# A change to a kernel

A Trainium2 kernel in raw Bass. Each change is traced through the code before it is run; then its result is given, and at the end why.

## The inputs

From the reference program:

~~~python
D_MODEL = 1024
BATCH = 1
SEQ = 512
DEPTH = 2
ROPE_THETA = 500000.0
NORM_EPS = 1e-6
Q_BLOCK = 128
NEG_INF = -1e30
MLA_HEADS = 8
MLA_Q_RANK = 256
MLA_KV_RANK = 128
MLA_NOPE_DIM = 64
MLA_ROPE_DIM = 32
MLA_V_DIM = 64
MLA_QK_DIM = MLA_NOPE_DIM + MLA_ROPE_DIM
NSA_HEADS = 8
NSA_KV_HEADS = 2
NSA_GROUP = NSA_HEADS // NSA_KV_HEADS
NSA_HEAD_DIM = 64
NSA_ROT_DIM = NSA_HEAD_DIM // 4
NSA_BRANCHES = 3
CMP_LEN = 32
CMP_STRIDE = 16
CMP_HIDDEN = 128
SLC_LEN = 64
SLC_TOPK = 16
WINDOW = 512
FORCE_SCORE = 1e6
D_MIX = MLA_HEADS * MLA_V_DIM + NSA_HEADS * NSA_HEAD_DIM
D_FF = 2816
CONV_WIDTH = 3
IN_SPLITS = (MLA_Q_RANK, MLA_KV_RANK, MLA_ROPE_DIM, NSA_HEADS * NSA_HEAD_DIM,
             NSA_BRANCHES * 2 * NSA_KV_HEADS * NSA_HEAD_DIM, NSA_HEADS * NSA_BRANCHES)
IN_COLS = sum(IN_SPLITS)
SPLIT_POINTS = tuple(int(v) for v in np.cumsum(IN_SPLITS)[:-1])
kernel_name = 'hybrid_mla_nsa_convffn'
_drawn_inputs = setup_inputs
def setup_inputs(seed: int = 0) -> dict:
    key = jax.random.key(seed)
    ks = jax.random.split(key, 20)
    def nrm(k, shape, scale):
        return jax.random.normal(k, shape, jnp.float32) * scale
    return {
        'x': nrm(ks[0], (BATCH, SEQ, D_MODEL), 1.0),
        'attn_norm': 1.0 + nrm(ks[1], (DEPTH, D_MODEL), 0.02),
        'w_in': nrm(ks[2], (DEPTH, D_MODEL, IN_COLS), D_MODEL ** -0.5),
        'mla_q_norm': 1.0 + nrm(ks[3], (DEPTH, MLA_Q_RANK), 0.02),
        'mla_kv_norm': 1.0 + nrm(ks[4], (DEPTH, MLA_KV_RANK), 0.02),
        'mla_w_uq': nrm(ks[5], (DEPTH, MLA_Q_RANK, MLA_HEADS * MLA_QK_DIM), MLA_Q_RANK ** -0.5),
        'mla_w_ukv': nrm(ks[6], (DEPTH, MLA_KV_RANK, MLA_HEADS * (MLA_NOPE_DIM + MLA_V_DIM)), MLA_KV_RANK ** -0.5),
        'nsa_gate_bias': nrm(ks[7], (DEPTH, NSA_HEADS * NSA_BRANCHES), 0.02),
        'nsa_cmp_pos': nrm(ks[8], (DEPTH, 2, CMP_LEN, NSA_HEAD_DIM), 0.1),
        'nsa_cmp_w1': nrm(ks[9], (DEPTH, 2, CMP_LEN * NSA_HEAD_DIM, CMP_HIDDEN), (CMP_LEN * NSA_HEAD_DIM) ** -0.5),
        'nsa_cmp_b1': nrm(ks[10], (DEPTH, 2, CMP_HIDDEN), 0.02),
        'nsa_cmp_w2': nrm(ks[11], (DEPTH, 2, CMP_HIDDEN, NSA_HEAD_DIM), CMP_HIDDEN ** -0.5),
        'w_out': nrm(ks[12], (DEPTH, D_MIX, D_MODEL), D_MIX ** -0.5),
        'ffn_norm': 1.0 + nrm(ks[13], (DEPTH, D_MODEL), 0.02),
        'ffn_w_up': nrm(ks[14], (DEPTH, D_MODEL, 2 * D_FF), D_MODEL ** -0.5),
        'ffn_conv_w': nrm(ks[15], (DEPTH, CONV_WIDTH, 2 * D_FF), CONV_WIDTH ** -0.5),
        'ffn_conv_b': nrm(ks[16], (DEPTH, 2 * D_FF), 0.02),
        'ffn_w_down': nrm(ks[17], (DEPTH, D_FF, D_MODEL), D_FF ** -0.5),
        'final_norm': 1.0 + nrm(ks[18], (D_MODEL,), 0.02),
    }
def setup_inputs(seed=0):
    import zlib
    import numpy as np
    out = dict(_drawn_inputs(seed))
    spreads = {}
    factors = {'attn_norm': 6.397,
     'mla_q_norm': 8.0,
     'mla_kv_norm': 8.0,
     'nsa_gate_bias': 8.0,
     'nsa_cmp_b1': 8.0,
     'ffn_conv_b': 2.718,
     'final_norm': 8.37,
     'ffn_norm': 3.126}
    for name, (base, spread) in spreads.items():
        noise = np.random.default_rng([zlib.crc32(name.encode()), seed]).standard_normal(out[name].shape)
        drawn = base * np.exp(spread * noise) if base else spread * noise
        out[name] = __import__('jax').numpy.asarray(drawn.astype(out[name].dtype))
    for name, factor in factors.items():
        out[name] = (out[name] * factor).astype(out[name].dtype)
    return out
~~~

## The kernel

This version passes the check below. Parts that the changes do not touch are left out, as marked.

~~~python
from contextlib import ExitStack
import numpy as np
import concourse.bass as bass
from concourse import mybir
F32 = mybir.dt.float32
F32R = mybir.dt.float32r
BF16 = mybir.dt.bfloat16
ALU = mybir.AluOpType
ACT = mybir.ActivationFunctionType
AX = mybir.AxisListType.X
P = 128
D = 1024
S = 512
L = 2
T = S // P
KD = D // P
# ... lines 17 to 19 left out
H = 8
QR, KVR, ROPE, NOPE, VD = 256, 128, 32, 64, 64
QK = NOPE + ROPE
HD = 64
ROT = HD // 4
G = 2
BR = 3
GROUP = H // G
CLEN, CSTRIDE, CHID = 32, 16, 128
NC = (S - CLEN) // CSTRIDE + 1
NCP = NC + 1
# ... lines 31 to 35 left out
COL_GATE = COL_KV + BR * 2 * G * HD
# ... lines 37 to 40 left out
MT = CLEN * HD // P
LAT = 3
KP_LAST = (1, 2, 3, 0)
CMP_COLS = 2 * NCP
# ... lines 45 to 55 stand in the diff
C_END = C_B1 + 2
SLOTS = 4
POS_WIN = 2
POS_UKV = POS_WIN + CH * KD // 2
POS_UQ = POS_UKV + 1
POS_CMP = POS_UQ + 2
POS_WOUT = -(-(POS_CMP + 4) // SLOTS) * SLOTS
POS_UP = POS_WOUT + KD
# ... lines 64 to 67 left out
assert POS_WOUT % SLOTS == 0 and POS_UP % SLOTS == 0 and POS_DOWN % SLOTS == 0
RAW_POS = [p for p in range(POS_WIN, POS_END) if not POS_CMP + 4 <= p < POS_WOUT]
# ... lines 70 to 72 left out
CMP_POS = list(range(POS_CMP, POS_CMP + 4))
LOADS_PER_SLOT = [sum(p % SLOTS == s for p in RAW_POS) for s in range(SLOTS)]
ITEMS = [("c", 0), ("c", 1), ("k", 0), ("q", 0), ("q", 1), ("q", 2), ("q", 3), ("k", 1)]
NI = len(ITEMS)
# ... lines 77 to 83 stand in the diff
    "hi_done": len(SPLIT_POS), "lo_done": len(SPLIT_POS), "split_used": len(USED_POS), "cmp_used": 4,
    "win_acc": CH * (T - 1), "pj_act": CH * T // 2, "pj_dve": CH * T // 2,
    "lat_sq": 1, "lat_ready": 1, "kpe_ready": 1, "lat_tp": 4, "cols_tp": 1, "lat_hi": 4,
    "lat_lo": 3, "kpe_lo": 1, "cols_ready": 1,
    "q_roped": 1, "k_roped": 1, "gate_in": 1, "gate_exp": 1, "gates_ready": 1,
    "v_acc": T, "v_ready": T, "qk_acc": 3 * H // 2, "qf_done": H, "qh_done": H, "kh_done": H // 2, "q_ready": H,
    "kl_done": H // 2,
    "sc_done": U, "max_done": U, "exp_done": U, "p_done": U, "t_done": U, "pt_done": U, "pv_done": U // 2,
# ... lines 92 to 100 left out
def at(s, l, n):
    return l * PER_LAYER[s.name] + (n + CREDIT.get(s.name, 0))
# ... lines 103 to 149 left out
def hybrid_layers(nc, a, out):
    with ExitStack() as ctx:
# ... lines 152 to 160 left out
        ht_hi = sb("ht_hi", [P, KD, S], F32R)
        ht_lo = sb("ht_lo", [P, KD, S], F32R)
# ... lines 163 to 168 left out
        ident_b = sb("ident_b", [P, P], BF16)
        causal = sb("causal", [P, P])
        causal_b = sb("causal_b", [P, P], BF16)
# ... lines 172 to 191 left out
        gate_e = sb("gate_e", [P, T, H * BR])
        gates = sb("gates", [P, T, H * BR])
        hid = sb("hid", [P, 2, G, NCP])
        hid_b = sb("hid_b", [P, 2])
        v_cmp = sb("v_cmp", [P, G, HD])
# ... lines 197 to 202 left out
        qs = sb("qs", [P, 8, S], F32R, attn)
        ks = sb("ks", [P, 8, S], F32R, attn)
        vm = sb("vm", [P, T, H * VD], F32, attn)
# ... lines 206 to 218 left out
        kc_hi, kc_lo = [b[:, :, P - NCP:P] for b in (kcz_hi, kcz_lo)]
# ... lines 220 to 222 left out
        scp = vm[:, 0:2, :].rearrange("p a (t h c) -> p (a t) h c", t=T // 2, h=H)
# ... lines 224 to 230 left out
        ps = ctx.enter_context(nc.psum_tensor("ps", [P, 8, S], F32))
# ... lines 232 to 240 left out
        lo_done = sem("lo_done")
# ... lines 242 to 257 left out
        gate_in = sem("gate_in")
        gate_exp = sem("gate_exp")
# ... lines 260 to 266 left out
        q_ready = sem("q_ready")
        kl_done = sem("kl_done")
        sc_done = sem("sc_done")
        max_done = sem("max_done")
        exp_done = sem("exp_done")
        p_done = sem("p_done")
        t_done = sem("t_done")
        pt_done = sem("pt_done")
# ... lines 275 to 279 left out
        k_twice = sem("k_twice")
        it_dve = sem("it_dve")
# ... lines 282 to 290 left out
        kch_done = sem("kch_done")
        kvc_ready = sem("kvc_ready")
        cs_acc = sem("cs_acc")
        cs_out = sem("cs_out")
        cs_back = sem("cs_back")
        cs_in = sem("cs_in")
        cs_max = sem("cs_max")
        cs_sub = sem("cs_sub")
        cs_exp = sem("cs_exp")
# ... lines 300 to 302 left out
        pct_ready = sem("pct_ready")
# ... lines 304 to 320 left out
        act_chain = ctx.enter_context(nc.semaphore("act_chain"))
# ... lines 322 to 388 left out
        def split(l, pos, turn=0):
            return at(lo_done, l, nth(SPLIT_POS, pos) + turn)
        def used(l, pos, turn=0):
# ... lines 392 to 406 left out
        def split_hi(act, l, pos, turn=0, turns=0):
# ... lines 408 to 411 left out
            else:
                act.wait_ge(split_used, at(split_used, l, back * len(USED_POS) + nth(USED_POS, prev) + turn))
# ... lines 414 to 416 left out
        def split_lo(dve, l, pos, turn=0):
            dve.wait_ge(hi_done, at(hi_done, l, nth(SPLIT_POS, pos) + turn))
# ... lines 419 to 421 left out
            last.then_inc(lo_done, 1)
# ... lines 423 to 425 left out
        def unit(u):
            i, n = ORDER[u % T], u // T
            if u < U_MLA:
                return i, n, 0
            n -= U_MLA // T
            return i, H // 2 + n // 2, n % 2
        def pt_half(u):
            return pts[(u // 2) % 2]
        def half_blocks(u):
            return max(unit(u)[0], unit(u - 1)[0]) + 1
        def pair_done(pair):
# ... lines 437 to 446 stand in the diff
            tt = nc.gpsimd.tensor_tensor
            def rotate(t, v, heads):
                c = rope[:, t, 0:ROT].unsqueeze(1).broadcast_to([P, heads, ROT])
                s = rope[:, t, ROT:2 * ROT].rearrange("p (a b) -> p a b", a=2).unsqueeze(1)\
                    .broadcast_to([P, heads, 2, ROT // 2])
                m0, m1 = tmp_pool[:, 0, 0:heads, :], tmp_pool[:, 1, 0:heads, :]
                tt(m0, v, c, ALU.mult)
                swapped = v.rearrange("p h (a b) -> p h a b", a=2)[:, :, ::-1, :]
                tt(m1.rearrange("p h (a b) -> p h a b", a=2), swapped, s, ALU.mult).then_inc(pool_chain, 1)
                pool.wait_ge(pool_chain, ch.next())
                return tt(v, m0, m1, ALU.add)
            with pool.Fori(0, L) as l:
# ... lines 459 to 461 left out
                pool.dma_start(norm_g[:, :], a["attn_norm"][bass.ds(l, 1), :].broadcast_to([P, D])).then_inc(g_loaded, 16)
# ... lines 463 to 481 left out
                tt(gate_e[:, :, :], proj[:, :, COL_GATE:COLS],
                   gate_b[:, :].unsqueeze(1).broadcast_to([P, T, H * BR]), ALU.add).then_inc(gate_in, 1)
# ... lines 484 to 501 left out
                tt(gelu_t, hid_flat, hid_flat, ALU.mult).then_inc(pool_chain, 1)
# ... lines 503 to 506 left out
                tt(gelu_t, gelu_t, hid_flat, ALU.mult).then_inc(pool_chain, 1)
# ... lines 508 to 515 left out
                def twice(g):
                    pool.wait_ge(it_dve, at(it_dve, l, ITEMS.index(("k", g)) + 1))
# ... lines 518 to 522 left out
                    last.then_inc(k_twice, 1)
                twice(0)
                pool.wait_ge(k_twice, at(k_twice, l, 1))
                pool.wait_ge(cs_max, at(cs_max, l, 1))
                tt(sc3, sc3, wide(0), ALU.subtract).then_inc(cs_sub, 1)
                pool.wait_ge(cs_factor, at(cs_factor, l, 1))
                tt(sc3, sc3, wide(1), ALU.mult).then_inc(pc_done, 1)
# ... lines 530 to 539 left out
        def _(act):
# ... lines 541 to 544 left out
            activate = nc.scalar.activation
            def norm_stats(l, w, t):
                act.wait_ge(x_done, at(x_done, l, w * T + t + 1))
                activate(ps[:, 2 * t:2 * t + 2, :], x[:, t, :].rearrange("p (a n) -> p a n", a=2), ACT.Square,
                                 scale=D ** -0.5, accum_out=ms[:, t:t + 1]).then_inc(act_chain, 1)
                act.wait_ge(act_chain, ch.next())
                activate(sd[:, t:t + 1], ms[:, t:t + 1], ACT.Sqrt, bias=eps[:, :]).then_inc(sd_done, 1)
# ... lines 552 to 558 left out
            with act.Fori(0, L) as l:
# ... lines 560 to 591 left out
                activate(lat_sd[:, :], lat_ms[:, :], ACT.Sqrt, bias=eps[:, :]).then_inc(lat_sq, 1)
# ... lines 593 to 598 left out
                for n in range(3):
                    act.wait_ge(lat_tp, at(lat_tp, l, n + 1))
                    activate(ht_hi[:, LAT + n, :], ps[:, n, :], ACT.Copy).then_inc(lat_hi, 1)
# ... lines 602 to 607 left out
                def q_hi(n):
                    act.wait_ge(qf_done, at(qf_done, l, n + 1))
                    activate(qs[:, 2 * (n % 4), :], qf[:, :], ACT.Copy).then_inc(qh_done, 1)
                def k_hi(pair, bank):
                    act.wait_ge(qk_acc, at(qk_acc, l, 3 * pair + 2))
                    for e in range(2):
                        last = activate(ks[0:NOPE, 4 * (pair % 2) + 2 * e, :], ps[e * NOPE:(e + 1) * NOPE, bank, :], ACT.Copy)
                    last.then_inc(kh_done, 1)
                q_hi(0)
# ... lines 617 to 623 stand in the diff
                    n = (unit(u)[0] + 1) * P
                    act.wait_ge(max_done, at(max_done, l, u + 1))
                    if u >= 3:
                        act.wait_ge(t_done, at(t_done, l, u - 2))
                    sc = score_banks(u)
                    for s in range(2):
                        last = activate(probs[:, u % 3, s, 0:n], sc[:, s, :], ACT.Exp,
                                        bias=nmax[:, u % 4, s:s + 1], accum_out=rsum[:, u % 4, s:s + 1])
                    last.then_inc(exp_done, 1)
                def evac_pt(u):
                    n = (unit(u)[0] + 1) * P
                    act.wait_ge(t_done, at(t_done, l, u + 1))
# ... lines 636 to 642 stand in the diff
                    activate(ht_hi[:, pair, :], ps[:, bank, :], ACT.Copy).then_inc(oh_done, 1)
                def item_hi(n):
                    kind, i = ITEMS[n]
                    act.wait_ge(it_tp, at(it_tp, l, n + 1))
                    for e in range(2):
                        own = halves(e)[0]
                        if kind == "k":
                            ins = activate(ks[own, 2 * (2 * i + e), :], ps[own, 7, :], ACT.Copy)
                        elif kind == "q":
                            ins = activate(qs[own, 2 * i + e, :], ps[own, 7, :], ACT.Copy, scale=HD ** -0.5)
                        else:
                            tok = ps[own, 7, :].rearrange("p (c m two) -> p two m c", two=2, m=MT // 2)
                            for part in range(2):
                                ins = activate(kst[i][0:HD, part * MT // 2:(part + 1) * MT // 2, e * NC:(e + 1) * NC],
# ... lines 657 to 681 stand in the diff
                        kv = HID_STEP.index(s)
                        act.wait_ge(cmp_used, at(cmp_used, l, 2 * kv + 2))
                        activate(hid_rows[:, kv, :], ps[0:CMP_COLS, 7, 0:CHID], ACT.Copy).then_inc(hid_out, 1)
                    if s == HIDT_STEP + 1:
                        act.wait_ge(gelu_in, at(gelu_in, l, 1))
                        activate(gelu_t, gelu_t, ACT.Exp, scale=-2.0 * (2.0 / np.pi) ** 0.5).then_inc(gelu_exp, 1)
                    if s == KVC_STEP:
                        act.wait_ge(kvc_acc, at(kvc_acc, l, 1))
                        act.wait_ge(kcz_ready, at(kcz_ready, l, 1))
                        activate(kc_hi[:, :, :], ps[:, 7, S - G * NCP:S].rearrange("p (g c) -> p g c", g=G), ACT.Copy)\
                            .then_inc(kch_done, 1)
                    if s in CS_STEP:
# ... lines 694 to 706 stand in the diff
                    split_hi(act, l, POS_WOUT + k)
                norm_stats(l, 1, 0)
                norm_stats(l, 1, 1)
# ... lines 710 to 719 left out
                def up_tail(f, fl, pos_turn):
# ... lines 721 to 727 left out
                    activate(silu[:, fl, :], conv[:, fl, 0, :], ACT.Silu).then_inc(silu_done, 1)
# ... lines 729 to 734 left out
                def g_split_hi(k, n, turn=0):
                    act.wait_ge(g_done, at(g_done, l, min(n + 1, FT) + turn))
                    if n >= 2:
                        act.wait_ge(split_used, used(l, POS_DOWN + n - 2, turn))
# ... lines 739 to 758 left out
            for t in range(T):
                act.wait_ge(x_done, at(x_done, L, t + 1))
                ins = activate(ps[:, 2 * t:2 * t + 2, :], x[:, t, :].rearrange("p (a n) -> p a n", a=2), ACT.Square,
                               scale=D ** -0.5, accum_out=ms[:, t:t + 1])
                ins.then_inc(act_chain, 1)
                act.wait_ge(act_chain, L * ch.per_layer + t + 1)
                activate(sd[:, t:t + 1], ms[:, t:t + 1], ACT.Sqrt, bias=eps[:, :]).then_inc(sd_done, 1)
        @block.vector
        def _(dve):
            ch = Steps(0)
            v = nc.vector
            tt, stt = v.tensor_tensor, v.scalar_tensor_tensor
            ch.per_layer = 2 * T + 3 + U_MLA + 2 * U_NSA + 6 + FT
            dve.sem_inc(lo_done, CREDIT["lo_done"])
# ... lines 773 to 777 left out
            v.tensor_copy(ident_b[:, :], ident[:, :]).then_inc(const_ready, 1)
# ... lines 779 to 806 left out
            with dve.Fori(0, L) as l:
# ... lines 808 to 880 left out
                def q_rows(n, bank):
                    dve.wait_ge(qk_acc, at(qk_acc, l, 3 * (n // 2) + (1, 3)[n % 2]))
                    if n >= 1:
                        dve.wait_ge(q_ready, at(q_ready, l, n))
                    tt(qf[:, :], ps[:, bank, :], table[:, :], ALU.mult).then_inc(qf_done, 1)
                def q_lo(n):
                    dve.wait_ge(qh_done, at(qh_done, l, n + 1))
                    i = 2 * (n % 4)
                    tt(qs[:, i + 1, :], qf[:, :], qs[:, i, :].bitcast(F32), ALU.subtract).then_inc(q_ready, 1)
                def k_lo(pair, bank):
                    dve.wait_ge(kh_done, at(kh_done, l, pair + 1))
                    for e in range(2):
                        c = 4 * (pair % 2) + 2 * e
                        last = tt(ks[0:NOPE, c + 1, :], ps[e * NOPE:(e + 1) * NOPE, bank, :], ks[0:NOPE, c, :].bitcast(F32),
                                  ALU.subtract)
                    last.then_inc(kl_done, 1)
# ... lines 897 to 901 left out
                def row_max(u):
                    n = (unit(u)[0] + 1) * P
                    dve.wait_ge(sc_done, at(sc_done, l, u + 1))
                    v.tensor_reduce(nmax[:, u % 4, :], score_banks(u), AX, ALU.max, negate=True)\
                        .then_inc(max_done, 1)
                def scale_probs(u):
                    n = (unit(u)[0] + 1) * P
                    dve.wait_ge(exp_done, at(exp_done, l, u + 1))
                    v.reciprocal(rinv[:, u % 4, :], rsum[:, u % 4, :]).then_inc(dve_chain, 1)
                    dve.wait_ge(dve_chain, ch.next())
                    r = rinv
                    if u >= U_MLA:
                        i, pair, branch = unit(u)
                        c = BR * 2 * (pair - H // 2) + 1 + branch
                        tt(rgate[:, u % 4, :], rinv[:, u % 4, :], gates[:, i, c:c + BR + 1:BR],
                           ALU.mult).then_inc(dve_chain, 1)
                        dve.wait_ge(dve_chain, ch.next())
                        r = rgate
                    for s in range(2):
                        last = v.tensor_scalar(probs[:, u % 3, s, 0:n], probs[:, u % 3, s, 0:n],
                                               r[:, u % 4, s:s + 1], None, ALU.mult)
                    last.then_inc(p_done, 1)
                def out_lo(pair, bank):
                    dve.wait_ge(oh_done, at(oh_done, l, pair + 1))
                    tt(ht_lo[:, pair, :], ps[:, bank, :], ht_hi[:, pair, :].bitcast(F32), ALU.subtract)\
                        .then_inc(ol_done, 1)
                def item_lo(n):
                    kind, i = ITEMS[n]
                    dve.wait_ge(it_act, at(it_act, l, n + 1))
                    for e in range(2):
                        own, other = halves(e)
                        if kind == "k":
                            c = 2 * (2 * i + e)
                            ins = tt(ks[own, c + 1, :], ps[own, 7, :], ks[own, c, :].bitcast(F32), ALU.subtract)
                        elif kind == "q":
                            ins = stt(out=qs[other, 2 * i + e, :], in0=ps[own, 7, :], scalar=HD ** -0.5,
                                      in1=qs[own, 2 * i + e, :].bitcast(F32), op0=ALU.mult, op1=ALU.subtract)
                        else:
                            tok = ps[own, 7, :].rearrange("p (c m two) -> p two m c", two=2, m=MT // 2)
                            for part in range(2):
                                ins = v.tensor_copy(kst[i][HD:P, part * MT // 2:(part + 1) * MT // 2,
                                                           e * NC:(e + 1) * NC], tok[:, 1, :, part:part + NC])
                    ins.then_inc(it_dve, 1)
                def cs_mask(b):
                    t2 = slice(b * T // 2, (b + 1) * T // 2)
                    dve.wait_ge(cs_back, at(cs_back, l, b + 1))
                    tt(scp[:, t2, :, :], ps[:, 7, :].rearrange("p (t h c) -> p t h c", t=T // 2, h=H),
                       cmask[:, t2, :].unsqueeze(2).broadcast_to([P, T // 2, H, NCP]), ALU.add).then_inc(cs_in, 1)
# ... lines 950 to 952 left out
                def cs_scale():
                    dve.wait_ge(cs_exp, at(cs_exp, l, 1))
# ... lines 955 to 957 left out
                    dve.wait_ge(dve_chain, ch.next())
                    tt(cstat[:, 0, :, :], cstat[:, 2, :, :], gates[:, :, 0:H * BR:BR], ALU.mult).then_inc(dve_chain, 1)
                    dve.wait_ge(dve_chain, ch.next())
# ... lines 961 to 971 stand in the diff
                        dve.wait_ge(dve_chain, ch.next())
                        for kv in range(2):
                            c = kv * CMP_COLS
                            last = v.tensor_scalar(hid[:, kv, :, 0:NC],
# ... lines 976 to 1004 stand in the diff
                        cs_scale()
                    if s == 3:
                        dve.wait_ge(gate_exp, at(gate_exp, l, 1))
# ... lines 1008 to 1018 stand in the diff
                    split_lo(dve, l, POS_WOUT + k)
                add_x(l, 1, 0)
                norm_rows(l, 1, 0)
# ... lines 1022 to 1035 left out
                def up_tail(f, fl, turn):
                    for tap in (1, 0):
                        for uv in range(2):
                            if tap == 1:
                                dve.wait_ge(t0_done, at(t0_done, l, turn + 2 * fl + uv + 1))
# ... lines 1041 to 1048 left out
                    dve.wait_ge(silu_done, at(silu_done, l, turn // 2 + fl + 1))
                    dve.wait_ge(conv_done, at(conv_done, l, turn // 2 + fl + 1))
# ... lines 1051 to 1059 left out
                def g_split_lo(k, n, turn=0):
                    dve.wait_ge(gh_done, at(gh_done, l, n + 1 + turn))
                    tt(g_lo[:, n % 2, :].unsqueeze(1), g_all[:, bass.ds(k, 1), :],
                       g_hi[:, n % 2, :].unsqueeze(1).bitcast(F32), ALU.subtract).then_inc(gl_done, 1)
# ... lines 1064 to 1086 left out
        def _(pe):
            mm = nc.tensor.matmul
# ... lines 1089 to 1102 left out
            with pe.Fori(0, L) as l:
# ... lines 1104 to 1124 left out
                def win_piece(c, n):
                    pos = POS_WIN + c * KD // 2 + n
                    kp = KP_LAST[n] if c == CH - 1 else n
                    pe.wait_ge(lo_done, split(l, pos))
                    w = [wslot(b, pos, [2, CW]) for b in (w_hi, w_lo)]
                    for kk in range(2):
                        k = 2 * kp + kk
                        first, final = n + kk == 0, n == KD // 2 - 1 and kk == 1
# ... lines 1133 to 1184 left out
                def keys(pair, bank):
                    c = slice(2 * pair * NOPE, 2 * (pair + 1) * NOPE)
                    mm3(ps[:, bank, :], [w[:, c] for w in ukv], lat(0, every), True, True).then_inc(qk_acc, 1)
                pe.wait_ge(lo_done, split(l, POS_UQ + 1))
                pe.wait_ge(lat_lo, at(lat_lo, l, 3))
                pe.wait_ge(kpe_lo, at(kpe_lo, l, 1))
                queries(0, 0)
# ... lines 1192 to 1198 stand in the diff
                def scores(u):
# ... lines 1200 to 1207 stand in the diff
                            c = 4 * (pair % 2) + 2 * s
                            mm3(sc[:, s, :], [qs[:, c, qt], qs[:, c + 1, qt]], [ks[:, c, 0:n], ks[:, c + 1, 0:n]],
                                True, False)
# ... lines 1211 to 1233 stand in the diff
                    _, pair, branch = unit(u)
                    n, q0 = half_blocks(u), (half_blocks(u) - 2) * P
                    pe.wait_ge(pt_done, at(pt_done, l, u + 1))
                    r = pair - H // 2
                    bank = 6 if r < 0 else 6 + r % 2
                    first = u % T == 1 and branch == 0
                    if first and pair > 0:
                        if r >= 2:
                            pe.wait_ge(ol_done, at(ol_done, l, pair - 1))
                        elif r == 1:
                            pe.wait_ge(pct_ready, at(pct_ready, l, G))
                        else:
                            pe.wait_ge(ol_done, at(ol_done, l, pair))
                    closing = r >= 0 and branch == 1 and u % T == T - 1
                    def compressed(hh, stop):
                        m, g = NCP * (hh % GROUP), hh // GROUP
                        return mm(ps[64 * (hh % 2):64 * (hh % 2) + HD, bank, :], v_cmp[m:m + NCP, g, :],
# ... lines 1251 to 1257 stand in the diff
                        q = P if b == n - 1 else 0
                        for s in range(2):
                            if r < 0:
                                v = vm[:, b, (2 * pair + s) * VD:(2 * pair + s + 1) * VD]
                            else:
                                c = COL_KV + (branch + 1) * 2 * G * HD + G * HD + r // 2 * HD
                                v = proj[:, b, c:c + HD]
                            last = mm(ps[64 * s:64 * s + VD, bank, q0 + q:q0 + 2 * P], v, pt_half(u)[:, s, b, q:2 * P],
                                      start=b == 0 and (first or r < 0),
                                      stop=b == n - 1 and (r < 0 or (closing and s == 0)))
                    if closing:
                        last = compressed(2 * r + 1, True)
                    last.then_inc(pv_done, 1)
                def item(n):
                    kind, i = ITEMS[n]
                    if n >= 1:
                        pe.wait_ge(it_act, at(it_act, l, n))
                        pe.wait_ge(it_dve, at(it_dve, l, n))
# ... lines 1276 to 1296 left out
                def project_out(t, slot_w, lhs, start, stop):
                    tk = slice(t * P, (t + 1) * P)
                    for hf in range(2):
                        last = mm3(ps[:, 2 * t + hf, :], [lhs[0][:, tk], lhs[1][:, tk]],
                                   [b[:, slot_w, hf * HALF:(hf + 1) * HALF] for b in (w_hi, w_lo)], start, stop)
                    return last
                def scores_back(b):
                    for t in range(2 * b, 2 * b + 2):
                        for g in range(G):
                            c = (t % 2) * G * P + g * P
# ... lines 1307 to 1330 stand in the diff
                            pe.wait_ge(v_ready, at(v_ready, l, 1))
                        elif s % T == 0:
                            pe.wait_ge(qf_done, at(qf_done, l, 2 * pair))
                        elif s % T == 1:
                            pe.wait_ge(qf_done, at(qf_done, l, 2 * pair + 1))
                        else:
                            pe.wait_ge(kl_done, at(kl_done, l, pair + 1))
                        if s - 1 in ITEM_STEP:
                            pe.wait_ge(it_dve, at(it_dve, l, ITEM_STEP.index(s - 1) + 1))
                        if s - 1 in HID_STEP:
# ... lines 1341 to 1357 stand in the diff
                            pe.wait_ge(qf_done, at(qf_done, l, min(s // 2 + 3, H)))
                    if s == ITEM_STEP[0]:
                        pe.wait_ge(q_roped, at(q_roped, l, 1))
                        pe.wait_ge(k_roped, at(k_roped, l, 1))
                    if s in ITEM_STEP:
                        n = ITEM_STEP.index(s)
                        if n == 2:
                            pe.wait_ge(kvc_ready, at(kvc_ready, l, 1))
                        if n == NI - 1:
                            pe.wait_ge(cs_in, at(cs_in, l, 2))
                        if s - 1 in CS_STEP:
                            pe.wait_ge(cs_out, at(cs_out, l, CS_STEP.index(s - 1) + 1))
                        item(n)
                    if s in HID_STEP:
                        if s == HID_STEP[0]:
                            pe.wait_ge(it_act, at(it_act, l, 2))
                            pe.wait_ge(it_dve, at(it_dve, l, 2))
# ... lines 1375 to 1397 left out
                    if s in CS_STEP:
                        g = CS_STEP.index(s)
                        n = sum(t < s for t in ITEM_STEP)
                        pe.wait_ge(it_dve, at(it_dve, l, n))
                        pe.wait_ge(kvc_ready, at(kvc_ready, l, 1))
# ... lines 1403 to 1408 left out
                    if s in BACK_STEP:
                        b = BACK_STEP.index(s)
                        if b == 0:
                            pe.wait_ge(cs_out, at(cs_out, l, G))
# ... lines 1413 to 1415 left out
                    if s in PC_STEP:
                        g = PC_STEP.index(s)
                        if g == 0:
                            pe.wait_ge(it_dve, at(it_dve, l, NI))
                            pe.wait_ge(pc_done, at(pc_done, l, 1))
                        else:
                            pe.wait_ge(pct_ready, at(pct_ready, l, g))
                        for t in range(T):
# ... lines 1424 to 1429 stand in the diff
                        if k == 0 and t == T - 1:
                            pe.wait_ge(ol_done, at(ol_done, l, H))
                        last = project_out(t, k % SLOTS, [ht_hi[:, k, :], ht_lo[:, k, :]], k == 0, False)
                    last.then_inc(split_used, 1)
                for t in range(T):
                    for k in range(KD - SLOTS, KD):
                        if t == 0:
                            pe.wait_ge(lo_done, split(l, POS_WOUT + k))
# ... lines 1438 to 1451 left out
                pe.wait_ge(lo_done, split(l, POS_UP))
# ... lines 1453 to 1455 left out
                pe.wait_ge(lo_done, split(l, POS_UP + 1))
# ... lines 1457 to 1459 left out
                up_half(POS_UP, 0, 0, slice(two, S)).then_inc(split_used, 1)
                up_half(POS_UP + 1, 1, 0, slice(three, S)).then_inc(split_used, 1)
                for uv in range(2):
                    pe.wait_ge(lo_done, split(l, POS_UP + 2 + uv))
                    up_half(POS_UP + 2 + uv, 4 + uv, 0).then_inc(split_used, 1)
                with pe.Fori(0, FT // 2 - 1) as j:
                    for e in range(2):
                        pe.wait_ge(g_done, at(g_done, l, e + 1 + 2 * j))
                        for uv in range(2):
                            pos = POS_UP + SLOTS + 2 * e + uv
                            pe.wait_ge(lo_done, split(l, pos, SLOTS * j))
                            up_half(pos, 4 * e + uv, SLOTS * j).then_inc(split_used, 1)
                g_pair = [[g_hi[:, slot, :], g_lo[:, slot, :]] for slot in range(2)]
                def down_ready(n, turn=0):
                    pe.wait_ge(lo_done, split(l, POS_DOWN + n, turn))
                    pe.wait_ge(gl_done, at(gl_done, l, n + 1 + turn))
# ... lines 1476 to 1521 left out
~~~

## The check

Each version is built for the chip and then run in the instruction-level simulator with its race detector on. The run must end, and the outputs must be finite and agree with the reference within bounds. A version can fail by a data race, a semaphore race, a deadlock, NaN or inf, wrong values, a read of memory that it has not written, or a refusal by the build. The simulator fills memory that was never written with NaN and refuses most reads of bytes that still belong to an earlier tile.

## Change 1, to the kernel above

~~~diff
--- before.py
+++ after.py
@@ -45,11 +45,9 @@
 U_MLA = (H // 2) * T
 U_NSA = (H // 2) * 2 * T
 U = U_MLA + U_NSA
-LAG = 4
+LAG = 5
+T_LAG = 3
 ORDER = (2, 3, 0, 1)
-PT_FIRST_MLA = (0, 2)
-VALUES_FIRST = (4, 6)
-PT_FIRST_NSA = (0, 1, 2)
 C_TAP, C_CB = 0, TAPS * 2 * FT
 C_POS = C_CB + 2 * FT
 C_B1 = C_POS + 2 * MT
@@ -77,7 +75,8 @@
 QK_STEPS = U_MLA - T
 ITEM_STEP = [3, 5, 12, 13, 14, 16, 17, 23]
 HID_STEP, HIDT_STEP, KVC_STEP = [6, 7], 8, 11
-CS_STEP, BACK_STEP, CS_MAX_STEP, CS_SCALE_STEP, PC_STEP = [15, 18], [19, 20], 21, 23, [25, 26]
+CS_STEP, BACK_STEP, CS_MAX_STEP, CS_SCALE_STEP, PC_STEP = [15, 18], [21, 22], 23, 25, [27, 28]
+V_ORDER = (3, 1, 0, 2)
 PER_LAYER = {
     "x_done": 2 * T, "sd_done": 2 * T, "hn_done": 2 * T, "tp_done": 4 * T, "hh_done": 4 * T,
     "hl_done": 4 * T,
@@ -437,10 +436,11 @@
             n = pair + 1 if pair < H // 2 else H // 2 + 2 * (pair - H // 2 + 1)
             return n * T // 2
         def score_banks(u):
-            n = (unit(u)[0] + 1) * P
-            if u >= U_MLA and 2 * n <= S:
-                return ps[:, 2 * (u % 2), 0:2 * n].rearrange("p (a n) -> p a n", a=2)
-            return ps[:, 2 * (u % 2):2 * (u % 2) + 2, 0:n]
+            i = unit(u)[0]
+            n = (i + 1) * P
+            if i < 2:
+                return ps[:, 5 - i, 0:2 * n].rearrange("p (a n) -> p a n", a=2)
+            return ps[:, 6 - 2 * i:8 - 2 * i, 0:n]
         @block.gpsimd
         def _(pool):
             ch = Steps(2 * (T + T * BR) + 3)
@@ -617,7 +617,7 @@
                 k_hi(0, 1)
                 q_hi(1)
                 for n in range(T):
-                    t = T - 1 - n
+                    t = V_ORDER[n]
                     act.wait_ge(v_acc, at(v_acc, l, n + 1))
                     activate(vm[:, t, :], ps[:, 4 + t, :], ACT.Copy).then_inc(v_ready, 1)
                 def exps(u):
@@ -636,7 +636,7 @@
                     if u >= 4:
                         act.wait_ge(pv_done, at(pv_done, l, u // 2 - 1))
                     b, q = n // P, (n // P - 1) % 2 * P
-                    activate(pt_half(u)[:, :, 0:b, q:q + P], ps[:, 4:6, 0:n].rearrange("p a (b q) -> p a b q", q=P),
+                    activate(pt_half(u)[:, :, 0:b, q:q + P], score_banks(u).rearrange("p a (b q) -> p a b q", q=P),
                              ACT.Copy).then_inc(pt_done, 1)
                 def evac_out(pair, bank):
                     act.wait_ge(pv_done, at(pv_done, l, pair_done(pair)))
@@ -657,25 +657,17 @@
                                                tok[:, 0, :, part:part + NC], ACT.Copy)
                     ins.then_inc(it_act, 1)
                 for s in range(U + LAG):
-                    early = s % T in (PT_FIRST_MLA if s < U_MLA else PT_FIRST_NSA)
-                    if early and 0 <= s - 2 < U:
-                        evac_pt(s - 2)
-                    if s < QK_STEPS and s % T == 1:
-                        k_hi(s // T + 1, 7)
-                    if s < U:
-                        exps(s)
-                    if s < QK_STEPS and s % 2 == 0:
-                        q_hi(s // 2 + 2)
-                    if s == 2:
-                        act.wait_ge(gate_in, at(gate_in, l, 1))
-                        activate(gates[:, :, :], gate_e[:, :, :], ACT.Exp, scale=-1.0).then_inc(gate_exp, 1)
+                    if 0 <= s - T_LAG < U:
+                        evac_pt(s - T_LAG)
                     if LAG <= s < U_MLA + LAG and (s - LAG) % T == T - 1:
                         evac_out((s - LAG) // T, 6)
                     if s - LAG >= U_MLA and (s - LAG - U_MLA) % (2 * T) == 2 * T - 1:
                         pair = (s - LAG - U_MLA) // (2 * T)
                         evac_out(H // 2 + pair, 6 + pair % 2)
-                    if not early and 0 <= s - 2 < U:
-                        evac_pt(s - 2)
+                    if s < QK_STEPS and s % T == 1:
+                        k_hi(s // T + 1, 7)
+                    if s < QK_STEPS and s % 2 == 0:
+                        q_hi(s // 2 + 2)
                     if s in ITEM_STEP:
                         item_hi(ITEM_STEP.index(s))
                     if s in HID_STEP:
@@ -694,13 +686,18 @@
                         g = CS_STEP.index(s)
                         act.wait_ge(cs_acc, at(cs_acc, l, g + 1))
                         activate(cs_t[g], ps[:, 7, :], ACT.Copy).then_inc(cs_out, 1)
-                    if s == CS_MAX_STEP + 1:
-                        act.wait_ge(cs_sub, at(cs_sub, l, 1))
-                        activate(scp, scp, ACT.Exp).then_inc(cs_exp, 1)
                     if s in PC_STEP:
                         g = PC_STEP.index(s)
                         act.wait_ge(pc_tp, at(pc_tp, l, g + 1))
                         activate(pct[:, g, :], ps[:, 7, :], ACT.Copy).then_inc(pct_ready, 1)
+                    if s < U:
+                        exps(s)
+                    if s == 2:
+                        act.wait_ge(gate_in, at(gate_in, l, 1))
+                        activate(gates[:, :, :], gate_e[:, :, :], ACT.Exp, scale=-1.0).then_inc(gate_exp, 1)
+                    if s == CS_MAX_STEP + 1:
+                        act.wait_ge(cs_sub, at(cs_sub, l, 1))
+                        activate(scp, scp, ACT.Exp).then_inc(cs_exp, 1)
                     if s == U_MLA + 4 * T:
                         split_hi(act, l, POS_WOUT)
                 for k in range(1, KD):
@@ -961,11 +958,13 @@
                     tt(cstat[:, 1, :, :], cstat[:, 0, :, :],
                        rowok[:, :].unsqueeze(2).broadcast_to([P, T, H]), ALU.mult).then_inc(cs_factor, 1)
                 for s in range(U + LAG):
-                    if s < U:
-                        row_max(s)
-                    if s - 1 in ITEM_STEP:
-                        item_lo(ITEM_STEP.index(s - 1))
-                    if s == HIDT_STEP + 1:
+                    if s < QK_STEPS and s % 2 == 0:
+                        q_rows(s // 2 + 2, 7)
+                    if s < QK_STEPS and s % T == 1:
+                        k_lo(s // T + 1, 7)
+                    if s in ITEM_STEP:
+                        item_lo(ITEM_STEP.index(s))
+                    if s == HIDT_STEP:
                         dve.wait_ge(hid_tp, at(hid_tp, l, 1))
                         pos = ps[:, 7, 0:2 * CMP_COLS].rearrange("p (a c) -> p a c", a=2)[:, :, 2 * NC]
                         tt(hid_b[:, :], pos, cols[:, C_B1:C_B1 + 2], ALU.add).then_inc(dve_chain, 1)
@@ -976,29 +975,32 @@
                                                    ps[:, 7, c:c + G * NC].rearrange("p (g c) -> p g c", g=G),
                                                    hid_b[:, kv:kv + 1], None, ALU.add)
                         last.then_inc(hid_in, 1)
-                    if s == HIDT_STEP + 2:
+                    if s == KVC_STEP:
+                        dve.wait_ge(kch_done, at(kch_done, l, 1))
+                        tt(kc_lo[:, :, :], ps[:, 7, S - G * NCP:S].rearrange("p (g c) -> p g c", g=G),
+                           kc_hi[:, :, :].bitcast(F32), ALU.subtract)
+                        v.tensor_copy(v_cmp[:, :, :], ps[:, 7, 0:G * HD].rearrange("p (g c) -> p g c", g=G))\
+                            .then_inc(kvc_ready, 1)
+                    if s in BACK_STEP:
+                        cs_mask(BACK_STEP.index(s))
+                    if s < U:
+                        row_max(s)
+                    if s < QK_STEPS and s % 2 == 0:
+                        q_lo(s // 2 + 2)
+                    if 0 <= s - 1 < U:
+                        scale_probs(s - 1)
+                    if LAG <= s < U_MLA + LAG and (s - LAG) % T == T - 1:
+                        out_lo((s - LAG) // T, 6)
+                    if s - LAG >= U_MLA and (s - LAG - U_MLA) % (2 * T) == 2 * T - 1:
+                        pair = (s - LAG - U_MLA) // (2 * T)
+                        out_lo(H // 2 + pair, 6 + pair % 2)
+                    if s == HIDT_STEP + 1:
                         dve.wait_ge(gelu_exp, at(gelu_exp, l, 1))
                         v.tensor_scalar(gelu_t, gelu_t, 1.0, None, ALU.add).then_inc(dve_chain, 1)
                         dve.wait_ge(dve_chain, ch.next())
                         v.reciprocal(gelu_t, gelu_t).then_inc(dve_chain, 1)
                         dve.wait_ge(dve_chain, ch.next())
                         tt(hid_flat, hid_flat, gelu_t, ALU.mult).then_inc(hid_ready, 1)
-                    if s == KVC_STEP + 1:
-                        dve.wait_ge(kch_done, at(kch_done, l, 1))
-                        tt(kc_lo[:, :, :], ps[:, 7, S - G * NCP:S].rearrange("p (g c) -> p g c", g=G),
-                           kc_hi[:, :, :].bitcast(F32), ALU.subtract)
-                        v.tensor_copy(v_cmp[:, :, :], ps[:, 7, 0:G * HD].rearrange("p (g c) -> p g c", g=G))\
-                            .then_inc(kvc_ready, 1)
-                    if s - 1 in BACK_STEP:
-                        cs_mask(BACK_STEP.index(s - 1))
-                    if s < QK_STEPS and s % 2 == 0:
-                        q_rows(s // 2 + 2, 7)
-                    if 0 <= s - 1 < U:
-                        scale_probs(s - 1)
-                    if s < QK_STEPS and s % T == 1:
-                        k_lo(s // T + 1, 7)
-                    if s < QK_STEPS and s % 2 == 1:
-                        q_lo(s // 2 + 2)
                     if s == CS_MAX_STEP:
                         cs_less_max()
                     if s == CS_SCALE_STEP:
@@ -1008,11 +1010,6 @@
                         v.tensor_scalar(gates[:, :, :], gates[:, :, :], 1.0, None, ALU.add).then_inc(dve_chain, 1)
                         dve.wait_ge(dve_chain, ch.next())
                         v.reciprocal(gates[:, :, :], gates[:, :, :]).then_inc(gates_ready, 1)
-                    if LAG <= s < U_MLA + LAG and (s - LAG) % T == T - 1:
-                        out_lo((s - LAG) // T, 6)
-                    if s - LAG >= U_MLA and (s - LAG - U_MLA) % (2 * T) == 2 * T - 1:
-                        pair = (s - LAG - U_MLA) // (2 * T)
-                        out_lo(H // 2 + pair, 6 + pair % 2)
                     if s == U_MLA + 4 * T + 1:
                         split_lo(dve, l, POS_WOUT)
                 for k in range(1, KD):
@@ -1192,7 +1189,7 @@
                 keys(0, 1)
                 queries(1, 2)
                 for n in range(T):
-                    t = T - 1 - n
+                    t = V_ORDER[n]
                     pe.wait_ge(pj[t % 2], at(pj[t % 2], l, 3 * T // 2 + t // 2 + 1))
                     mm3(ps[:, 4 + t, :], lat(0, slice(t * P, (t + 1) * P)), [w[:, H * NOPE:] for w in ukv], True,
                         True).then_inc(v_acc, 1)
@@ -1200,8 +1197,8 @@
                     i, pair, branch = unit(u)
                     n = (i + 1) * P
                     qt = slice(i * P, (i + 1) * P)
-                    if u >= 2:
-                        pe.wait_ge(exp_done, at(exp_done, l, u - 1))
+                    if u >= T:
+                        pe.wait_ge(pt_done, at(pt_done, l, u - T + 1))
                     sc = score_banks(u)
                     for s in range(2):
                         if u < U_MLA:
@@ -1211,23 +1208,17 @@
                         else:
                             h = 2 * (pair - H // 2) + s
                             c = 4 * (h // GROUP) + 2 * branch
-                            first = s == 0 or 2 * n > S
-                            mm(sc[:, s, :], qs[:, h, qt], ks[:, c, 0:n], start=first, stop=False)
+                            mm(sc[:, s, :], qs[:, h, qt], ks[:, c, 0:n], start=True, stop=False)
                             mm(sc[:, s, :], qs[:, h, qt], ks[:, c + 1, 0:n], start=False, stop=False)
-                        if u < U_MLA or 2 * n > S:
-                            last = mm(sc[:, s, n - P:n], ident_b[:, :], causal_b[:, :], start=False, stop=True)
-                    if u >= U_MLA and 2 * n <= S:
-                        last = mm(sc[:, :, n - P:n], ident_b[:, :],
-                                  causal_b[:, :].unsqueeze(1).broadcast_to([P, 2, P]), start=False, stop=True)
+                        last = mm(sc[:, s, n - P:n], ident_b[:, :], causal_b[:, :], start=False, stop=True)
                     last.then_inc(sc_done, 1)
                 def turn(u):
                     i = unit(u)[0]
                     pe.wait_ge(p_done, at(p_done, l, u + 1))
-                    if u >= 1:
-                        pe.wait_ge(pt_done, at(pt_done, l, u))
+                    sc = score_banks(u)
                     for s in range(2):
                         for b in range(i + 1):
-                            last = nc.tensor.transpose(ps[:, 4 + s, b * P:(b + 1) * P],
+                            last = nc.tensor.transpose(sc[:, s, b * P:(b + 1) * P],
                                                        probs[:, u % 3, s, b * P:(b + 1) * P], ident[:, :])
                     last.then_inc(t_done, 1)
                 def values(u):
@@ -1251,7 +1242,7 @@
                                   pct[m:m + NCP, g, :], start=False, stop=stop)
                     if closing:
                         if r == 0:
-                            pe.wait_ge(pct_ready, at(pct_ready, l, G))
+                            pe.wait_ge(pct_ready, at(pct_ready, l, 1))
                             settle(pe)
                         compressed(2 * r, False)
                     for b in range(n):
@@ -1307,24 +1298,8 @@
                             last = nc.tensor.transpose(ps[:, 7, c:c + P], cs_t[g][:, t * P:(t + 1) * P], ident[:, :])
                     last.then_inc(cs_back, 1)
                 for s in range(U + LAG):
-                    if s < U_MLA and s % T == 0:
-                        pe.wait_ge(q_ready, at(q_ready, l, 2 * (s // T) + 2))
-                        pe.wait_ge(kl_done, at(kl_done, l, s // T + 1))
-                    if s == U_MLA:
-                        pe.wait_ge(it_dve, at(it_dve, l, 5))
-                        pe.wait_ge(k_twice, at(k_twice, l, 1))
-                    if s == U_MLA + GROUP * T:
-                        pe.wait_ge(k_twice, at(k_twice, l, 2))
-                    if s < U:
-                        scores(s)
-                    if s == 1:
+                    if s == 2:
                         pe.wait_ge(v_ready, at(v_ready, l, T))
-                    if s in (U + 1, U + 2):
-                        pe.wait_ge(exp_done, at(exp_done, l, U))
-                        pe.wait_ge(lo_done, split(l, POS_WOUT))
-                        project_out(s - U - 1, 0, [ht_hi[:, 0, :], ht_lo[:, 0, :]], True, False)
-                    if s >= LAG and s in VALUES_FIRST and s % 2 == 1:
-                        values(s - LAG)
                     if s < QK_STEPS and s % T < 3:
                         pair = s // T + 1
                         if s == 0:
@@ -1341,17 +1316,15 @@
                             pe.wait_ge(hid_out, at(hid_out, l, HID_STEP.index(s - 1) + 1))
                         if s - 1 == HIDT_STEP:
                             pe.wait_ge(hid_in, at(hid_in, l, 1))
-                        if s - 1 == KVC_STEP:
-                            pe.wait_ge(kvc_ready, at(kvc_ready, l, 1))
                         if s % T == 1:
                             keys(pair, 7)
                         else:
                             queries(2 * pair + (s % T) // 2, 7)
-                    if s >= LAG and s not in VALUES_FIRST and s % 2 == 1:
+                    if 0 <= s - T_LAG < U:
+                        turn(s - T_LAG)
+                    if s >= LAG and (s - LAG) % 2 == 1:
                         values(s - LAG)
-                    if 0 <= s - 2 < U:
-                        turn(s - 2)
-                    if T <= s <= QK_STEPS:
+                    if T - 1 <= s <= QK_STEPS:
                         if s < QK_STEPS and s % T == 1:
                             pe.wait_ge(kl_done, at(kl_done, l, s // T + 2))
                         else:
@@ -1424,6 +1397,22 @@
                             last = nc.tensor.transpose(ps[:, 7, t * P:(t + 1) * P],
                                                        scp[:, t, g * GROUP:(g + 1) * GROUP, :], ident[:, :])
                         last.then_inc(pc_tp, 1)
+                    if s < U_MLA and s % T == 0:
+                        pe.wait_ge(q_ready, at(q_ready, l, 2 * (s // T) + 2))
+                        pe.wait_ge(kl_done, at(kl_done, l, s // T + 1))
+                    if s == U_MLA:
+                        pe.wait_ge(it_dve, at(it_dve, l, 4))
+                        pe.wait_ge(k_twice, at(k_twice, l, 1))
+                    if s == U_MLA + 2 * T:
+                        pe.wait_ge(it_dve, at(it_dve, l, 5))
+                    if s == U_MLA + GROUP * T:
+                        pe.wait_ge(k_twice, at(k_twice, l, 2))
+                    if s < U:
+                        scores(s)
+                    if s in (U + 1, U + 2):
+                        pe.wait_ge(pt_done, at(pt_done, l, s - T_LAG))
+                        pe.wait_ge(lo_done, split(l, POS_WOUT))
+                        project_out(s - U - 1, 0, [ht_hi[:, 0, :], ht_lo[:, 0, :]], True, False)
                 for k in range(KD - SLOTS):
                     pe.wait_ge(lo_done, split(l, POS_WOUT + k))
                     for t in range(2 if k == 0 else 0, T):
~~~

### Trace

1. Hunks in order.
- Constants: `LAG = 5`, `T_LAG = 3`, the early lists dropped. BACK moves to 21, 22, CS_MAX to 23, CS_SCALE to 25, PC to 27, 28. `V_ORDER = (3, 1, 0, 2)` is new.
- `score_banks`: PSUM bank by `i`.
- ACT: V order; `evac_pt` reads `score_banks(u)`; loop reordered, with `exps(s)` late.
- DVE: `q_rows`, `k_lo`, `item_lo`, HIDT, KVC and `cs_mask` precede `row_max`; `q_lo` moves to even steps.
- PE: V order; `scores` waits `pt_done`; `start=True` for both heads and a causal matmul per head; `turn` writes into the score banks; the closing wait drops to 1; loop reordered; `project_out` waits `pt_done`.

2. Bank map. `ORDER = (2, 3, 0, 1)`, so u%4 = 0 gives i=2 and banks 2,3; 1 gives i=3 and banks 0,1; 2 gives i=0 and bank 5, 256 columns; 3 gives i=1 and bank 4, 512 columns. No view crosses a bank, and bank 6 and bank 7 stay free for values and items.

3. Can unit u overwrite a live bank? Unit u-4 has the same i. `pe.wait_ge(pt_done, at(pt_done, l, u - T + 1))` at u=4 asks for 1, the evacuation of unit 0; at u=47 it asks for 44, unit 43. Inside a unit the order is `sc_done`, `max_done`, `exp_done`, `p_done`, `t_done`, `pt_done`, each waited on by the next user. `turn` waits `p_done`, which follows `exp_done`, so the transposes overwrite scores already read by both readers. No two engines meet in one bank.

4. Does the second `start=True` in a shared bank damage head 0? In bank 4 or 5, head 0's products and its causal matmul all precede head 1's first matmul, since `last = mm(sc[:, s, n - P:n], ...)` is now inside the `s` loop. The Trainium skill's PSUM page says the first-matmul flag clears bits over the bank and leaves data, and that matmuls land in program order. Head 0 has nothing left to add. The old single start was needed because one causal matmul served both heads afterwards; that form is gone. The later transposes overwrite too.

5. First use of each bank. `scores(0)` takes 2 and 3: bank 2 held `queries(1, 2)`, covered by `q_ready` 2. Bank 3's earlier use is in left-out lines; `lat_lo`, `kpe_lo` and then DVE's `q_ready` are waited on. `scores(1)` takes 0 and 1: `q_ready` 2 and `kl_done` 1 at s=0. `scores(2)` takes bank 5 and `scores(3)` bank 4, which hold V products: `if s == 2: pe.wait_ge(v_ready, at(v_ready, l, T))` stands ahead of both. V_ORDER starts with t=3, bank 7, so `v_ready` 1 at s=0 frees bank 7 for `queries(2, 7)`. PE and ACT use the same permutation, and each `pj` wait is computed from t itself.

6. Bank 7 traffic. s=2 queries(3); s=3 waits `qf_done` min(4,8)=4, met by `q_rows(3)` at DVE step 2, before `item(0)`. The widened range `T - 1 <= s` supplies exactly this. s=5: keys(2), then `kl_done` 3, then item(1). s=6: `it_dve` 2, queries(5), `qf_done` 6, HID. s=8: `hid_out` 2, queries(6), `qf_done` 7, HIDT. s=9: `hid_in` 1, keys(3). s=11: `qf_done` 8, KVC. s=12: item(2) waits `kvc_ready`. The removed KVC wait needed s=12 under `s < QK_STEPS` = 12, so it was dead. Items at 13, 14; CS at 15 waits `it_dve` 5; item at 16 waits `cs_out` 1; CS at 18 waits `it_dve` 7; back at 21 waits `cs_out` 2; item(7) at 23 waits `cs_in` 2; PC at 27 waits `it_dve` 8 and `pc_done`.

7. Is there a cycle with the new in-step order? Step 5: PE issues keys(2), turn(2), waits `kl_done` 3. ACT does evac_pt(2), then k_hi(2). DVE does k_lo(2) before row_max(5). PE then does item(1), ACT item_hi, DVE item_lo, PE scores(5), DVE row_max, ACT exps. Consistent. Step 8: PE queries(6), turn(5), values(3), `qf_done` 7, HIDT, scores(8); DVE q_rows(6), HIDT part, row_max(8), q_lo(6); ACT evac_pt(5), evac_out(0), q_hi(6), exps(8). `evac_out(0)` needs `pv_done` 2, from values(1) at 6 and values(3) at 8, issued before PE's wait. No cycle. Step 9: DVE's gelu part follows row_max(9), and ACT's gelu exp needs only `gelu_in`, fed by `hid_in` from DVE step 8.

8. Buffers of two, three and four. `probs[u % 3]`: exps(u) waits `t_done` u-2, meaning turn(u-3), issued at PE step u before scores(u). `nmax[u % 4]`: row_max(u) follows scale_probs(u-4), which waited `exp_done`. `pts`: evac_pt(4), ACT step 7, waits `pv_done` 1, from values(1) at PE step 6; evac_pt(6), step 9, waits 2, from values(3) at 8. values(u) at u+5 follows evac_pt(u) at u+3. Parity: `(s - LAG) % 2 == 1` gives u = 1, 3, ..., 47.

9. `qs` and `ks` reuse now that queries precede scores. q_hi(4) at step 4 overwrites slot 0 of pair 0; queries(4) follows scores(3) on PE. k_hi(2) at step 5 follows likewise. item(2) at 12 writes ks slots 0 to 3 of pair 2, last read by scores(11). q2 at 16 writes qs 4,5, last read by scores(15). k1 at 23 writes ks 4 to 7, last used in MLA at 15.

10. Is `it_dve` 4 too low at s=16? r=0 uses heads 0,1: k0 and q0 are items 2 and 3, so 4 covers them. At s=24 heads 2,3 need q1, item 4: `it_dve` 5. At s=32 `k_twice` 2 follows `it_dve` 8, which includes q2 and q3.

11. `scp` lies on `vm[:, 0:2, :]`. The last vm read is values(15) at s=20. BACK at 21 follows on PE, and `cs_mask` waits `cs_back`. Closed by the moved BACK steps. The chain 23 `cs_max`, pool `cs_sub`, ACT exp at 24, DVE scale at 25, pool `pc_done`, PE 27 runs forward only.

12. Closing of r=0: values(23) at s=28 precedes PC(1) in that step, so G would never come; 1 comes from ACT step 27. Is 1 enough? `g = hh // GROUP` is 0 for hh 0 and 1, so only `pct[:, 0]` is read. values(25) at 30 waits `pct_ready` G before opening bank 7. The body of `settle` is left out.

13. Output. out_lo(0) at 8 precedes values(5) at 10; out_lo(3) at 20 precedes values(17) at 22; out_lo(4) at 28 precedes values(33) at 38; out_lo(5) at 36 precedes values(41) at 46. project_out(0) at s=49 writes banks 0,1, last unit 45: `pt_done` 46 suffices. At 50, banks 2,3, last unit 44: 47 suffices. Banks 4,5 follow the loop, after values(47) at 52 waited `pt_done` 48. Banks 6,7 wait `ol_done` H.

14. DVE chain: each moved block keeps its own increments and `ch.next()` calls together, and the number of blocks is unchanged, so `ch.per_layer` still fits.

15. Weighing: no fault is found. The riskiest new access is the transpose into the live score bank, closed by `pe.wait_ge(p_done, at(p_done, l, u + 1))` and, for reuse, by the `pt_done` wait in `scores`. Residual risk sits in left-out lines (`settle`, bank 3 before the loop, aliases). The forecast is a pass.

Verdict before the run: it passes the check (chance of passing: 88 in 100).

### Result

The version passed the check. It also gave the right result on a Trainium2 chip.

## Why change 1 passed

A near version failed with a data race:

~~~text
RaceCondition: Single-core race (core 0)
READ(vm) without proper synchronization with prior op WRITE(vm) which is DVE instruction #208, but this READ is only synchronized with DVE instructions through #207.
Prior Instruction I-2804 : DVE TensorTensor wait:S[cs_back]>=R[DVE_tmp_2216] out=[dt.float32@vm_set:[[2048, 128], [1, 512]]] in=[dt.float32@ps_set+3584:[[4096, 128], [1, 512]], dt.float32@cmask_set:[[128, 128], [32, 2], [0, 8], [1, 32]]] op=AluOpType.add  update:S[cs_in]++1
[cut]
~~~

From that version to this one:

~~~diff
--- before.py
+++ after.py
@@ -76,5 +76,5 @@
 ITEM_STEP = [3, 5, 12, 13, 14, 16, 17, 23]
 HID_STEP, HIDT_STEP, KVC_STEP = [6, 7], 8, 11
-CS_STEP, BACK_STEP, CS_MAX_STEP, CS_SCALE_STEP, PC_STEP = [15, 18], [19, 20], 21, 23, [25, 26]
+CS_STEP, BACK_STEP, CS_MAX_STEP, CS_SCALE_STEP, PC_STEP = [15, 18], [21, 22], 23, 25, [27, 28]
 V_ORDER = (3, 1, 0, 2)
 PER_LAYER = {
@@ -1243,5 +1243,5 @@
                     if closing:
                         if r == 0:
-                            pe.wait_ge(pct_ready, at(pct_ready, l, G))
+                            pe.wait_ge(pct_ready, at(pct_ready, l, 1))
                             settle(pe)
                         compressed(2 * r, False)
~~~

The tightest place is the memory shared by `vm` and `scp`: `scp` is a view of `vm[:, 0:2, :]`. With `LAG = 5`, the last read of `vm`, in `values(15)`, is issued at PE step 20.

`cs_mask` writes `scp` and waits only for `cs_back`. In the passing version `BACK_STEP` is `[21, 22]`, so PE issues the transposes that raise `cs_back` after `values(15)`. The Trainium skill's TensorE page says matmuls start and complete in program order, so the wait covers the reads.

The near version had `[19, 20]`. There `cs_back` could rise at step 19, and DVE could write `vm` while PE still had `values(15)` to issue. Its message names that write: a DVE TensorTensor add waiting on `cs_back`, updating `cs_in`, reading `ps_set` and `cmask_set`, with 512 columns of `vm_set` as output. It reports a read of `vm` synchronised with DVE only through #207, while the write is #208. The message does not print the reading instruction; `values(15)` is the likely one.

The deciding rule comes from the code: all reads of `vm` must precede, on PE, the increment that releases the writer of its alias. The message confirms the violation.

The trace in hindsight. The forecast was right. Step 11 decided it: `values(15)` at 20, BACK at 21, `cs_mask` behind `cs_back`. Step 5 leaves bank 3 before the loop to left-out lines, step 12 leaves the body of `settle`, and step 14 counts against `ch.per_layer` with some of its `ch.next()` calls left out. The pass in the simulator settles these doubts for the check, and the chip run gave the right result.

To carry over. When a pipeline lag grows, recompute the step of the last read of every buffer that a later stage reuses under another name, and check that the semaphore releasing the new writer is raised after that read.
